# A change to a kernel

A Trainium2 kernel in Tile. Each change is traced through the code before it is run; then its result is given, and at the end why.

## The inputs

From the reference program:

~~~python
D_MODEL = 1024
BATCH = 1
SEQ = 2048
DEPTH = 1
N_MIXERS = 2
N_MEM = 256
MEM_HEADS = 4
MEM_HD = 64
SB_HEADS = 12
SB_HD = 64
SB_BLOCK = 128
HG_HEADS = 6
HG_DK = 128
HG_DV = 128
HG_CHUNK = 64
D_FF = 4 * D_MODEL
D_MIX = SB_HEADS * SB_HD + MEM_HEADS * MEM_HD
SB_PROJ = 3 * SB_HEADS * SB_HD + MEM_HEADS * MEM_HD
HG_PROJ = 2 * HG_HEADS * HG_DK + 2 * HG_HEADS * HG_DV + MEM_HEADS * MEM_HD
N_LAYERS_A = (DEPTH + N_MIXERS - 1) // N_MIXERS
N_LAYERS_B = (DEPTH + N_MIXERS - 2) // N_MIXERS
DN_ALPHA = (2 * DEPTH) ** 0.25
DN_BETA = (8 * DEPTH) ** -0.25
LN_EPS = 1e-5
RMS_EPS = 1e-6
kernel_name = "hybrid_stickbreak_hgrn2_memxattn_deepnorm"
_drawn_inputs = setup_inputs
def setup_inputs(seed: int = 0) -> dict:
    key = jax.random.key(seed)
    ks = jax.random.split(key, 16)
    d_hg = HG_HEADS * HG_DK
    nrm = jax.random.normal
    return {
        "x": nrm(ks[0], (BATCH, SEQ, D_MODEL), jnp.float32),
        "mem": nrm(ks[1], (BATCH, N_MEM, D_MODEL), jnp.float32),
        "w_in_sb": nrm(ks[2], (N_LAYERS_A, D_MODEL, SB_PROJ), jnp.float32) * D_MODEL ** -0.5,
        "w_in_hg": nrm(ks[3], (N_LAYERS_B, D_MODEL, HG_PROJ), jnp.float32) * D_MODEL ** -0.5,
        "w_mem_kv": nrm(ks[4], (DEPTH, D_MODEL, 2 * MEM_HEADS * MEM_HD), jnp.float32) * D_MODEL ** -0.5,
        "lower_bounds": 1.0 + 0.1 * nrm(ks[5], (DEPTH, d_hg), jnp.float32),
        "hg_norm_g": 1.0 + 0.05 * nrm(ks[6], (N_LAYERS_B, HG_HEADS * HG_DV), jnp.float32),
        "w_out": nrm(ks[7], (DEPTH, D_MIX, D_MODEL), jnp.float32) * (D_MIX ** -0.5 * DN_BETA),
        "ln_mix_g": 1.0 + 0.05 * nrm(ks[8], (DEPTH, D_MODEL), jnp.float32),
        "ln_mix_b": 0.02 * nrm(ks[9], (DEPTH, D_MODEL), jnp.float32),
        "w_up": nrm(ks[10], (DEPTH, D_MODEL, D_FF), jnp.float32) * D_MODEL ** -0.5,
        "w_down": nrm(ks[11], (DEPTH, D_FF, D_MODEL), jnp.float32) * (D_FF ** -0.5 * DN_BETA),
        "ln_ffn_g": 1.0 + 0.05 * nrm(ks[12], (DEPTH, D_MODEL), jnp.float32),
        "ln_ffn_b": 0.02 * nrm(ks[13], (DEPTH, D_MODEL), jnp.float32),
    }
def setup_inputs(seed=0):
    import zlib
    import numpy as np
    out = dict(_drawn_inputs(seed))
    spreads = {}
    factors = {'ln_mix_b': 2.728, 'ln_ffn_b': 2.755}
    for name, (base, spread) in spreads.items():
        noise = np.random.default_rng([zlib.crc32(name.encode()), seed]).standard_normal(out[name].shape)
        drawn = base * np.exp(spread * noise) if base else spread * noise
        out[name] = __import__('jax').numpy.asarray(drawn.astype(out[name].dtype))
    for name, factor in factors.items():
        out[name] = (out[name] * factor).astype(out[name].dtype)
    return out
~~~

## The kernel

This version passes the check below.

~~~python
import math
from contextlib import ExitStack, nullcontext
import concourse.bass as bass
import concourse.tile as tile
from concourse import mybir
from concourse.masks import make_identity
from concourse._compat import with_exitstack
F32 = mybir.dt.float32
F16 = mybir.dt.float16
BF16 = mybir.dt.bfloat16
AF = mybir.ActivationFunctionType
ALU = mybir.AluOpType
AX = mybir.AxisListType
P = 128
C = 512
HD = 64
ALPHA = 2.0 ** 0.25
EPS = 1e-5
SX = 2.0 ** 5
SW = 2.0 ** 11
SP = 2.0 ** 14
SH = 2.0 ** 2
SD = 2.0 ** 12
ISQ = 1.0 / SW
SCORE = HD ** -0.5 / (SX * SX)
ISSUE = mybir.DependencyInfo(mybir.DependencyClass.NoSync, mybir.DependencyReason.DATA)
MASKED = -(2.0 ** 66)
@with_exitstack
def trunk_layer(ctx: ExitStack, tc: tile.TileContext, x, mem, w_in, w_kv, w_out,
                g1, b1, w_up, w_down, g2, b2, out):
    nc = tc.nc
    V, A, G, T = nc.vector, nc.scalar, nc.gpsimd, nc.tensor
    S, D = x.shape
    KT = D // P
    NM = mem.shape[0]
    NMB = NM // P
    MF = w_kv.shape[1] // 2
    SBW = (w_in.shape[1] - MF) // 3
    NP = SBW // P
    MP = MF // P
    NKO = w_out.shape[0] // P
    FF = w_up.shape[1]
    NF = FF // P
    NT = S // P
    NC = S // C
    TB = C // P
    NH = D // C
    HB = KT // 2
    sb = ctx.enter_context(tc.tile_pool(name="sb", bufs=1))
    banks = ExitStack()
    pools = {}
    def open_banks(**bufs):
        banks.close()
        pools["ps"] = banks.enter_context(tc.tile_pool(name="ps", bufs=1, space=bass.MemoryType.PSUM))
        pools["bufs"] = bufs
    ctx.callback(banks.close)
    open_banks(z=3, pt=2, av=1, pj=2)
    dr = ctx.enter_context(tc.tile_pool(name="dr", bufs=1, space=bass.MemoryType.DRAM))
    DMA_ROWS = [(h, i) for h in range(2) for i in (0, 1, 2, 3)]
    DMA_DIAG = [(h, 3) for h in range(2)]
    DMA_MEM = [0, 1, 2, 3]
    BY_FIRST = ((1, 4, 7), (2,))
    BY_LAST = ((), ())
    FIRSTN = 2
    BUFS = dict(X=16, g=14, st=3, ws=4, et=5, be=3, p2=6, tt=2, pw=4, g2=1)
    def sbt(tag, shape, dt, name):
        return sb.tile(shape, dt, tag=tag, name=name, bufs=BUFS[tag])
    def pst(tag, name):
        return pools["ps"].tile([P, C], F32, tag=tag, name=name, bufs=pools["bufs"][tag])
    free_banks = [("pj",)]
    bank_i = [0]
    def pst_any(name):
        bank_i[0] += 1
        return pst(free_banks[0][bank_i[0] % len(free_banks[0])], name)
    idf = sb.tile([P, P], F32, name="idf")
    make_identity(nc, idf)
    idb = sb.tile([P, P], BF16, name="idb")
    make_identity(nc, idb)
    mask = sb.tile([P, P], BF16, name="mask")
    G.memset(mask, MASKED)
    G.affine_select(out=mask, in_=mask, pattern=[[1, P]], compare_op=ALU.is_ge, fill=0.0,
                    base=0, channel_multiplier=-1)
    zero = sb.tile([P, 1], F32, name="zero")
    V.memset(zero, 0.0)
    NCT = 3
    cts = []
    for i in range(NCT):
        ct = sb.tile([P, C + 1], F32, name=f"ct{i}")
        V.memset(ct[:, C:C + 1], 1.0)
        cts.append(ct)
    ct_i = [0]
    hot = [0]
    def split_w(w, src, scale, on_pool):
        if on_pool:
            V.tensor_scalar(src, src, scale, None, ALU.mult)
            V.tensor_copy(w[:, 0, :], src)
            G.tensor_tensor(w[:, 1, :], src, w[:, 0, :], ALU.subtract)
        else:
            A.activation(w[:, 0, :], src, AF.Copy, scale=scale)
            V.scalar_tensor_tensor(w[:, 1, :], src, scale, w[:, 0, :], ALU.mult, ALU.subtract)
        return w
    def early():
        return tc.high_priority() if hot[0] else nullcontext()
    def load_cols(w, c0, name, on_pool=True):
        s = sbt("st", [P, KT, P], F32, name + "s")
        with early():
            nc.sync.dma_start(s, w[:, c0:c0 + P].rearrange("(k p) f -> p k f", p=P))
            wt = split_w(sbt("ws", [P, 2, D], F16, name), s.rearrange("p k f -> p (k f)"), SW, on_pool)
        return wt.rearrange("p j (k f) -> p j k f", f=P)
    def load_cols2(w, c0, name):
        hi = sbt("ws", [P, KT, 2 * P], F16, name + "h")
        lo = sbt("ws", [P, KT, 2 * P], F16, name + "l")
        for i in range(2):
            ks = slice(i * HB, (i + 1) * HB)
            s = sbt("st", [P, HB, 2 * P], F32, f"{name}s{i}")
            with early():
                nc.sync.dma_start(s, w[i * HB * P:(i + 1) * HB * P, c0:c0 + 2 * P].rearrange("(k p) f -> p k f", p=P))
                V.tensor_scalar(s, s, SW, None, ALU.mult)
                V.tensor_copy(hi[:, ks, :], s)
                G.tensor_tensor(lo[:, ks, :], s, hi[:, ks, :], ALU.subtract)
        return hi, lo
    trail = []
    pace = {}
    def mark(ins, cost):
        trail.append(((trail[-1][0] if trail else 0.0) + cost, ins))
    def set_pace(total, lead):
        pace.clear()
        if trail and total:
            pace.update(marks=list(trail), total=total, lead=lead, done=0.0, at=0)
    def paced(ins, cost):
        if not pace:
            return
        marks = pace["marks"]
        want = (pace["done"] / pace["total"] - pace["lead"]) * marks[-1][0]
        pace["done"] += cost
        if want <= 0:
            return
        while pace["at"] + 1 < len(marks) and marks[pace["at"] + 1][0] <= want:
            pace["at"] += 1
        tc.add_manual_dep(ins.ins, marks[pace["at"]][1].ins.name, ISSUE, reason="paced")
    def split_ps(hi, lo, src, scale):
        with early():
            A.activation(hi, src, AF.Copy, scale=scale)
            V.scalar_tensor_tensor(lo, src, scale, hi, ALU.mult, ALU.subtract)
    xT = {}
    def make_xT(store, src_tiles, c, nm):
        for h in range(2):
            for j in range(2):
                t = sbt("X", [P, HB, C], F16, f"{nm}{j}{c}_{h}")
                for k in range(HB):
                    store[c, j, h * HB + k] = t[:, k, :]
            for k in range(h * HB, (h + 1) * HB):
                pt = pst("pt", f"xt{c}_{k}")
                for i in range(TB):
                    T.transpose(pt[:, i * P:(i + 1) * P], src_tiles[i][:, k * P:(k + 1) * P], idf)
                split_ps(store[c, 0, k], store[c, 1, k], pt, SX)
    def xs(store, c, j, k, sl=slice(0, C)):
        return store[c, j, k][:, sl]
    PASSES = ((0, 0), (0, 1), (1, 0))
    def stack_pairs(dst_a, dst_b, t):
        nc.sync.dma_start(dst_a[0:HD], t[0:HD, 0, :])
        nc.sync.dma_start(dst_a[HD:P], t[0:HD, 1, :])
        nc.sync.dma_start(dst_b[0:HD], t[HD:P, 0, :])
        nc.sync.dma_start(dst_b[HD:P], t[HD:P, 1, :])
    mT = []
    kvm = []
    def mem_load():
        kvm.append(sbt("g", [P, 2, 2 * MP * NM], F16, "kvm"))
        memt = []
        for m in range(NMB):
            t = sbt("st", [P, D], F32, f"mem{m}")
            nc.sync.dma_start(t, mem[m * P:(m + 1) * P, :])
            memt.append(t)
        mT.extend(sbt("ws", [P, KT, NM], F16, f"mT{j}") for j in range(2))
        for k2 in range(KT // 2):
            pt = pst("pt", f"mt{k2}")
            for kk in range(2):
                for m in range(NMB):
                    T.transpose(pt[:, kk * NM + m * P:kk * NM + (m + 1) * P],
                                memt[m][:, (2 * k2 + kk) * P:(2 * k2 + kk + 1) * P], idf)
            ptv = pt.rearrange("p (k m) -> p k m", m=NM)
            split_ps(mT[0][:, 2 * k2:2 * k2 + 2, :], mT[1][:, 2 * k2:2 * k2 + 2, :], ptv, SX)
    def km():
        return kvm[0][:, 0].rearrange("p (h m) -> p h m", m=NM)
    def vm():
        return kvm[0][:, 1].rearrange("p (m h j f) -> p m h j f", m=NMB, h=MP, j=2)
    def mem_keys(hp, wt):
        pp = pst_any(f"kmp{hp}")
        n = 0
        for k in range(KT):
            for a, b in PASSES:
                T.matmul(pp[:, :NM], lhsT=wt[:, a, k, :], rhs=mT[b][:, k, :], start=n == 0, stop=n == 3 * KT - 1)
                n += 1
        t = sbt("tt", [P, 2, C], F16, f"kmt{hp}")
        split_ps(t[:, 0, :NM], t[:, 1, :NM], pp[:, :NM], ISQ)
        stack_pairs(km()[:, 2 * hp, :], km()[:, 2 * hp + 1, :], t[:, :, :NM])
    def mem_values(hp, wt):
        pp = pst_any(f"vmp{hp}")
        for m in range(NMB):
            n = 0
            for k in range(KT):
                for a, b in PASSES:
                    T.matmul(pp[:, m * P:(m + 1) * P], lhsT=mT[b][:, k, m * P:(m + 1) * P], rhs=wt[:, a, k, :],
                             start=n == 0, stop=n == 3 * KT - 1)
                    n += 1
        ppv = pp[:, :NM].rearrange("p (m f) -> p m f", m=NMB)
        split_ps(vm()[:, :, hp, 0, :], vm()[:, :, hp, 1, :], ppv, ISQ)
    kv_work = [(mem_keys, hp, hp * P, f"wkm{hp}") for hp in range(MP)]
    kv_work += [(mem_values, hp, MF + hp * P, f"wvm{hp}") for hp in range(MP)]
    def mem_kv():
        mem_load()
        for fn, hp, c0, nm in kv_work:
            fn(hp, load_cols(w_kv, c0, nm))
            yield
    def load_x(c):
        xtile = []
        for i in range(c * TB, (c + 1) * TB):
            t = sbt("g", [P, D], F32, f"x{i}")
            nc.sync.dma_start(t, x[i * P:(i + 1) * P, :])
            xtile.append(t)
        make_xT(xT, xtile, c, "xT")
    def proj_cols(wt, c, name):
        pp = pst_any(name)
        n = 0
        for a, b in PASSES:
            for k in range(KT):
                mm = T.matmul(pp, lhsT=wt[:, a, k, :], rhs=xs(xT, c, b, k), start=n == 0, stop=n == 3 * KT - 1)
                if k == 0:
                    paced(mm, KT * C)
                n += 1
        return pp
    def q_chunk(wt, c, name):
        pp = proj_cols(wt, c, "p" + name)
        t = sbt("tt", [P, 2, C], F16, "t" + name)
        split_ps(t[:, 0, :], t[:, 1, :], pp, ISQ)
        q = sbt("g", [P, 4, C], F16, name)
        for h in range(2):
            for d in range(2):
                nc.sync.dma_start(q[d * HD:(d + 1) * HD, 2 * h:2 * h + 2, :], t[h * HD:(h + 1) * HD, :, :])
        return q
    mix = [dr.tile([TB, P, NKO, 2, P], F16, name=f"mix{c}") for c in range(NC)]
    def store_mix(av, c, ko, name):
        t = sbt("p2", [P, TB, 2, P], F16, name)
        avv = av.rearrange("p (t n) -> p t n", n=P)
        with tc.high_priority():
            split_ps(t[:, :, 0, :], t[:, :, 1, :], avv, 1.0 / SP)
        nc.sync.dma_start(mix[c][:, :, ko, :, :].rearrange("t p j n -> p t j n"), t)
    rows_done = [0]
    rows_by = [BY_FIRST]
    def weights_T(dst, w, name, by_dma):
        n = w.shape[1] // P
        if by_dma:
            t = sbt("p2", [P, 2 * TB, P], F16, name)
            src = w.rearrange("p (n s) -> p n s", s=P)
            to = t
        else:
            pt = pst("pt", "p" + name)
            for i in range(n):
                mark(T.transpose(pt[:, i * P:(i + 1) * P], w[:, i * P:(i + 1) * P], idf), 2 * P)
            src = pt.rearrange("p (n s) -> p n s", s=P)[:, :n, :]
            to = dst
        hi, lo = to[:, 0:2 * n:2, :], to[:, 1:2 * n:2, :]
        if by_dma:
            r = rows_done[0] % 8
            rows_done[0] += 1
            if r in rows_by[0][0]:
                V.tensor_copy(hi, src)
            else:
                A.activation(hi, src, AF.Copy)
            (G if r in rows_by[0][1] else V).tensor_tensor(lo, src, hi, ALU.subtract)
        else:
            split_ps(hi, lo, src, 1.0)
        if by_dma:
            nc.sync.dma_start(dst[:, :2 * n, :], t[:, :2 * n, :].rearrange("p n s -> p (n s)"), transpose=True)
    def av_step(av, vv, pT, i0, first, last):
        for n, (a, b) in enumerate(PASSES):
            for h in range(2):
                mark(T.matmul(av[h * HD:(h + 1) * HD, i0 * P:].rearrange("p (t n) -> p t n", n=P), lhsT=vv(h, a),
                              rhs=pT(h, b)[:, i0:, :], start=first and n == 0, stop=last and n == 2), (C - i0 * P) / 2)
    def mem_attend():
        for hp in range(MP):
            wt = load_cols(w_in, 3 * SBW + hp * P, f"wqm{hp}")
            for c in range(NC):
                q = q_chunk(wt, c, f"qm{hp}_{c}")
                pT = sbt("pw", [P, TB, 2 * TB, P], F16, f"pm{hp}_{c}")
                for i in range(TB):
                    z = pst_any(f"zm{hp}_{c}_{i}")
                    for h in range(2):
                        for j in range(2):
                            T.matmul(z[:, h * NM:(h + 1) * NM], lhsT=q[:, 2 * h + j, i * P:(i + 1) * P],
                                     rhs=km()[:, 2 * hp + h, :], start=j == 0, stop=j == 1)
                    zv = z.rearrange("p (h m) -> p h m", h=2)
                    mx = sb.tile([P, 2], F32, name="mx", bufs=4)
                    V.tensor_reduce(mx, zv, axis=AX.X, op=ALU.max)
                    nmx = sb.tile([P, 2], F32, name="nmx", bufs=4)
                    V.tensor_scalar(nmx, mx, -SCORE, None, ALU.mult)
                    e = sbt("et", [P, C + 1], F32, f"em{hp}_{c}_{i}")
                    sm = sb.tile([P, 2], F32, name="sm", bufs=4)
                    for h in range(2):
                        A.activation(e[:, h * NM:(h + 1) * NM], zv[:, h, :], AF.Exp, bias=nmx[:, h:h + 1],
                                     scale=SCORE, accum_out=sm[:, h:h + 1])
                    rs = sb.tile([P, 2], F32, name="rs", bufs=4)
                    V.reciprocal(rs, sm)
                    for h in range(2):
                        V.tensor_scalar(e[:, h * NM:(h + 1) * NM], e[:, h * NM:(h + 1) * NM], rs[:, h:h + 1], SP,
                                        ALU.mult, ALU.mult)
                    weights_T(pT[:, i], e[:, :C], f"w{hp}_{c}_{i}", i in DMA_MEM)
                av = pst_any(f"avm{hp}_{c}")
                for m in range(NMB):
                    av_step(av, lambda h, j: vm()[:, m, hp, j, h * HD:(h + 1) * HD],
                            lambda h, j: pT[:, :, 2 * (h * NMB + m) + j, :], 0, m == 0, m == NMB - 1)
                store_mix(av, c, NP + hp, f"mm{hp}_{c}")
                yield
    kk, qq, vv = {}, {}, {}
    def proj_v(g):
        w = load_cols2(w_in, 2 * SBW + 2 * g * P, f"wv{g}")
        for c in range(NC):
            if c % 2 == 0:
                for ip in range(2):
                    vv[2 * g + ip, c // 2] = sbt("g", [P, 2 * TB, 2, P], F16, f"v{2 * g + ip}_{c}")
            for i2 in range(TB // 2):
                pp = pst_any(f"vp{g}_{c}_{i2}")
                for ii in range(2):
                    i = 2 * i2 + ii
                    n = 0
                    for a, b in PASSES:
                        for k in range(KT):
                            mm = T.matmul(pp[:, ii * 2 * P:(ii + 1) * 2 * P],
                                          lhsT=xs(xT, c, b, k, slice(i * P, (i + 1) * P)), rhs=w[a][:, k, :],
                                          start=n == 0, stop=n == 3 * KT - 1)
                            if k == 0:
                                paced(mm, KT * 2 * P)
                            n += 1
                ppv = pp.rearrange("p (t q f) -> p t q f", t=2, q=2)
                i = (c % 2) * TB + 2 * i2
                for ip in range(2):
                    vt = vv[2 * g + ip, c // 2]
                    split_ps(vt[:, i:i + 2, 0, :], vt[:, i:i + 2, 1, :], ppv[:, :, ip, :], ISQ)
                yield
    def proj_qk(p):
        wk = load_cols(w_in, SBW + p * P, f"wk{p}")
        wq = load_cols(w_in, p * P, f"wq{p}")
        kk[p] = [sbt("g", [P, S], F16, f"k{p}_{h}") for h in range(2)]
        for c in range(NC):
            pp = proj_cols(wk, c, f"kp{p}_{c}")
            t = sbt("tt", [P, 2, C], F16, f"kt{p}_{c}")
            split_ps(t[:, 0, :], t[:, 1, :], pp, ISQ)
            stack_pairs(kk[p][0][:, c * C:(c + 1) * C], kk[p][1][:, c * C:(c + 1) * C], t)
            yield
            qq[p, c] = q_chunk(wq, c, f"q{p}_{c}")
            yield
    def attend(p, c):
        if True:
            av = pst("av", f"av{p}_{c}")
            carry = None
            for pc in range(c, -1, -1):
                diag = pc == c
                pT = [sbt("pw", [P, TB, 2 * TB, P], F16, f"w{p}_{c}_{pc}_{h}") for h in range(2)]
                came, carry = carry, sb.tile([P, 2 * TB], F32, name="carry", bufs=3)
                for h in range(2):
                    for i in range(TB):
                        W = (i + 1) * P if diag else C
                        nm = f"{p}_{c}_{pc}_{i}_{h}"
                        z = pst("z", "z" + nm)
                        for j in range(2):
                            mark(T.matmul(z[:, :W], lhsT=qq[p, c][:, 2 * h + j, i * P:(i + 1) * P],
                                          rhs=kk[p][h][:, pc * C:pc * C + W], start=j == 0,
                                          stop=j == 1 and not diag), W)
                        if diag:
                            T.matmul(z[:, W - P:W], lhsT=idb, rhs=mask, start=False, stop=True)
                        ct = cts[ct_i[0] % NCT]
                        ct_i[0] += 1
                        A.activation(ct[:, C - W:C], z[:, :W], AF.Sigmoid, scale=-SCORE)
                        be = sbt("be", [P, C], F32, "b" + nm)
                        A.activation(be[:, :W], z[:, :W], AF.Sigmoid, scale=SCORE)
                        et = sbt("et", [P, C + 1], F32, "e" + nm)
                        init = SP if diag else came[:, h * TB + i:h * TB + i + 1]
                        V.tensor_tensor_scan(et[:, W::-1], ct[:, C:(C - W - 1 if W < C else None):-1],
                                             zero[:, 0:1].broadcast_to([P, W + 1]), init, ALU.mult, ALU.add)
                        if pc > 0:
                            V.tensor_copy(carry[:, h * TB + i:h * TB + i + 1], et[:, 0:1])
                        G.tensor_tensor(et[:, 1:W + 1], be[:, :W], et[:, 1:W + 1], ALU.mult)
                        weights_T(pT[h][:, i], et[:, 1:W + 1], "t" + nm,
                                  (h, i) in (DMA_DIAG if diag else DMA_ROWS))
                for sblk in range(TB):
                    vt = vv[p, pc // 2]
                    sv = (pc % 2) * TB + sblk
                    av_step(av, lambda h, j: vt[:, sv, j, h * HD:(h + 1) * HD], lambda h, j: pT[h][:, :, 2 * sblk + j, :],
                            sblk if diag else 0, diag and sblk == 0, pc == 0 and sblk == TB - 1)
            store_mix(av, c, p, f"m{p}_{c}")
    gb = {}
    def load_gb(g, b, tiles):
        for nm, t, k in (("g", g, 0), ("b", b, 1)):
            for n in range(NH):
                gb[nm, n] = tiles[n][k]
                nc.sync.dma_start(gb[nm, n], t[n * C:(n + 1) * C].rearrange("(o d) -> o d", o=1).broadcast_to([P, C]))
    def ln_stats(mv, r, name):
        st = sb.tile([P, NH, 6], F32, name="lnst", bufs=3)
        for n in range(NH):
            V.bn_stats(st[:, n, :], r[:, n * C:(n + 1) * C])
        V.bn_aggr(mv, st)
    def ln_rstd(mv, n, eps):
        ve = sb.tile([P, TB], F32, name="lnve", bufs=4)[:, :n]
        V.tensor_scalar(ve, mv[:, :, 1], eps, None, ALU.add)
        sd = sb.tile([P, TB], F32, name="lnsd", bufs=4)[:, :n]
        A.activation(sd, ve, AF.Sqrt)
        rs = sb.tile([P, TB], F32, name="lnrs", bufs=4)[:, :n]
        V.reciprocal(rs, sd)
        t = sb.tile([P, TB], F32, name="lnt", bufs=4)[:, :n]
        V.tensor_tensor(t, rs, rs, ALU.mult)
        V.tensor_tensor(t, t, ve, ALU.mult)
        V.tensor_scalar(t, t, -0.5, 1.5, ALU.mult, ALU.add)
        V.tensor_tensor(rs, rs, t, ALU.mult)
        return rs
    def ln_apply(r, mean, rstd, late):
        nb = sb.tile([P, 1], F32, name="lnnb", bufs=4)
        V.tensor_scalar(nb, mean, rstd, -1.0, ALU.mult, ALU.mult)
        A.activation(r, r, AF.Identity, bias=nb, scale=rstd)
        for n in range(NH):
            sl = r[:, n * C:(n + 1) * C]
            G.tensor_tensor(sl, sl, gb["g", n], ALU.mult)
            (G if late > n else V).tensor_tensor(sl, sl, gb["b", n], ALU.add)
    wo = []
    def load_wout():
        for k in range(NKO):
            s = sbt("st", [P, D], F32, f"wo{k}s")
            nc.sync.dma_start(s, w_out[k * P:(k + 1) * P, :])
            w = sbt("X", [P, 2, D], F16, f"wo{k}")
            wo.append(split_w(w, s, SW, True))
    acc = {}
    x1 = dr.tile([NT, P, D], F32, name="x1")
    def out_proj_load(tb):
        c, i = divmod(tb, TB)
        mt = sbt("ws", [P, NKO, 2, P], F16, f"mx{tb}")
        nc.sync.dma_start(mt, mix[c][i])
        acc[tb] = sbt("X" if tb < NT // 2 else "g", [P, D], F32, f"acc{tb}")
        nc.sync.dma_start(acc[tb], x[tb * P:(tb + 1) * P, :])
        return mt
    def out_proj(c, loaded=None):
        mv = sb.tile([P, TB, 2], F32, name="mv", bufs=2)
        for i in range(TB):
            tb = c * TB + i
            mt = loaded[i] if loaded else out_proj_load(tb)
            a = acc[tb]
            for n in range(NH):
                pp = pst_any(f"op{tb}_{n}")
                m = 0
                for ka, kb in PASSES:
                    for k in range(NKO):
                        mm = T.matmul(pp, lhsT=mt[:, k, ka, :], rhs=wo[k][:, kb, n * C:(n + 1) * C],
                                      start=m == 0, stop=m == 3 * NKO - 1)
                        if k == 0:
                            paced(mm, NKO * C)
                        m += 1
                sl = a[:, n * C:(n + 1) * C]
                with early():
                    V.scalar_tensor_tensor(sl, sl, ALPHA * SX * SW, pp, ALU.mult, ALU.add)
            ln_stats(mv[:, i, :], a, f"s{tb}")
            yield
        rs = ln_rstd(mv, TB, EPS * (SX * SW) ** 2)
        for i in range(TB):
            tb = c * TB + i
            ln_apply(acc[tb], mv[:, i, 0:1], rs[:, i:i + 1], 0)
            if tb >= NT // 2:
                nc.sync.dma_start(x1[tb], acc[tb])
    GROUP = 2
    LEAD = 0.1
    LEAD2 = -0.1
    NFP = FF // (2 * P)
    A11, A12, A22, S1, S2, S3, S4 = range(7)
    B11, B21, B22, T1, T2, T3, T4 = range(7)
    A21, B12 = S1, T1
    def split_sb(hi, lo, src, scale):
        with early():
            A.activation(hi, src, AF.Copy, scale=scale)
            V.scalar_tensor_tensor(lo, src, scale, hi, ALU.mult, ALU.subtract)
    def left_operands(half, rows, bank, tiles):
        c0, c1 = 2 * half, 2 * half + 1
        for n, s in enumerate((A11, S2, S1, A12, S3, A22, S4)):
            nm = f"op{half}_{s}"
            if n % 2:
                tiles[s] = sbt("pw", [P, TB, 2 * HB, P], F16, nm)
            else:
                tiles[s] = [sbt("g", [P, TB, HB, P], F16, f"{nm}_{j}") for j in range(2)]
        def put(s, i, src):
            if isinstance(tiles[s], list):
                pt = pst(bank, f"ot{half}_{s}_{i}")
                for k in range(HB):
                    T.transpose(pt[:, k * P:(k + 1) * P], src[:, k * P:(k + 1) * P], idf)
                split_ps(tiles[s][0][:, i], tiles[s][1][:, i], pt.rearrange("p (k n) -> p k n", n=P), SX)
                return
            t = sbt("p2", [P, 2, C], F16, f"ot{half}_{s}_{i}")
            split_sb(t[:, 0], t[:, 1], src, SX)
            with early():
                nc.sync.dma_start(tiles[s][:, i], t.rearrange("p j c -> p (j c)"), transpose=True)
        for i in range(TB):
            a0, a1 = rows(c0, i), rows(c1, i)
            tmp = [sbt(tag, [P, C], F32, f"os{half}_{i}_{n}") for n, tag in enumerate(("be", "et", "be", "et"))]
            put(A11, i, a0[:, :C])
            with early():
                V.tensor_tensor(tmp[0], a1[:, :C], a1[:, C:], ALU.add)
                V.tensor_tensor(tmp[1], tmp[0], a0[:, :C], ALU.subtract)
            put(S2, i, tmp[1])
            put(S1, i, tmp[0])
            put(A12, i, a0[:, C:])
            with early():
                G.tensor_tensor(tmp[2], a0[:, :C], a1[:, :C], ALU.subtract)
            put(S3, i, tmp[2])
            put(A22, i, a1[:, C:])
            with early():
                G.tensor_tensor(tmp[3], a0[:, C:], tmp[1], ALU.subtract)
            put(S4, i, tmp[3])
            yield
    def operand(tiles, s, j, k):
        return tiles[s][j][:, :, k, :] if isinstance(tiles[s], list) else tiles[s][:, :, j * HB + k, :]
    def right_sums(b11, b12, b21, b22, view, name):
        def diff(x, y, n):
            t = view(sbt("p2", [P, C], F32, f"t{n}_{name}"))
            G.tensor_tensor(t, x, y, ALU.subtract)
            return t
        t1 = diff(b12, b11, 1)
        t2 = diff(b22, t1, 2)
        t3 = diff(b22, b12, 3)
        t4 = diff(b21, t2, 4)
        return t1, t2, t3, t4
    def up(half, fp, ops, hl, wr, g, plain):
        nm = f"{half}_{fp}"
        raw = []
        for i in range(2):
            t = sbt("st", [P, HB, 2 * P], F32, f"wu{nm}_{i}")
            nc.sync.dma_start(t, w_up[i * HB * P:(i + 1) * HB * P, fp * 2 * P:(fp + 1) * 2 * P]
                              .rearrange("(k p) f -> p k f", p=P))
            raw.append(t)
        b11, b12 = raw[0][:, :, :P], raw[0][:, :, P:]
        b21, b22 = raw[1][:, :, :P], raw[1][:, :, P:]
        t1, t2, t3, t4 = right_sums(b11, b12, b21, b22, lambda t: t.rearrange("p (k f) -> p k f", f=P), nm)
        def right(*srcs):
            n = len(srcs)
            t = sbt("ws" if n == 2 else "p2", [P, n, 2, HB, P], F16, f"rt{nm}")
            for i, s in enumerate(srcs):
                split_sb(t[:, i, 0], t[:, i, 1], s, SW)
            return [t[:, i] for i in range(n)]
        r11, rt2 = right(b11, t2)
        rt1, r21 = right(t1, b21)
        rt3, rt4 = right(t3, t4)
        r22, = right(b22)
        def prod(bank, s, r, start):
            bv = bank.rearrange("p (t n) -> p t n", n=P)
            n = 0
            for a, b in PASSES:
                for k in range(HB):
                    T.matmul(bv, lhsT=r[:, a, k, :], rhs=operand(ops, s, b, k), start=start and n == 0,
                             stop=n == 3 * HB - 1, skip_group_check=not start)
                    n += 1
        def activate(t, s, src=None):
            A.activation(t, t if src is None else src, AF.Relu, scale=math.sqrt(SH) / (SX * SW))
            if s is not None:
                A.activation(hl[s][:, g, 0, :], t, AF.Square)
            A.activation(t, t, AF.Square)
            if s is not None:
                V.tensor_tensor(hl[s][:, g, 1, :], t, hl[s][:, g, 0, :], ALU.subtract)
        def put(s, t):
            split_sb(hl[s][:, g, 0, :], hl[s][:, g, 1, :], t, 1.0)
        def sums(h11, h12, h21, h22):
            s1 = sbt("be", [P, C], F32, f"s1_{nm}")
            V.tensor_tensor(s1, h21, h22, ALU.add)
            put(S1, s1)
            s2 = sbt("et", [P, C], F32, f"s2_{nm}")
            V.tensor_tensor(s2, s1, h11, ALU.subtract)
            put(S2, s2)
            V.tensor_tensor(h21, h11, h21, ALU.subtract)
            put(S3, h21)
            V.tensor_tensor(h12, h12, s2, ALU.subtract)
            put(S4, h12)
        ba = pst("bk", f"upa{nm}")
        bb = pst("bk", f"upb{nm}")
        bc = pst("bk", f"upc{nm}")
        prod(ba, A11, r11, True)
        u1 = sbt("be", [P, C], F32, f"u1_{nm}")
        A.activation(u1, ba, AF.Copy)
        prod(bb, S2, rt2, True)
        u2 = sbt("et", [P, C], F32, f"u2_{nm}")
        V.tensor_tensor(u2, bb, u1, ALU.add)
        prod(bc, S1, rt1, True)
        prod(ba, A12, r21, False)
        h11 = sbt("be", [P, C], F32, f"r_{nm}")
        activate(h11, A11, ba)
        prod(bb, S3, rt3, False)
        u3 = sbt("et", [P, C], F32, f"u3_{nm}")
        V.tensor_tensor(u3, bb, u1, ALU.add)
        V.tensor_tensor(u3, bc, u3, ALU.add)
        prod(bb, A22, rt4, False)
        V.tensor_tensor(u1, bb, u1, ALU.add)
        prod(bc, S4, r22, False)
        V.tensor_tensor(u2, bc, u2, ALU.add)
        activate(u3, A22)
        activate(u1, A21 if plain else None)
        activate(u2, A12)
        if not plain:
            sums(h11, u2, u1, u3)
        rows = []
        for f in range(2 * fp, 2 * fp + 2):
            t = sbt("st", [P, D], F32, f"wd{nm}_{f}")
            nc.sync.dma_start(t, w_down[f * P:(f + 1) * P, :])
            rows.append(t)
        b11, b12, b21, b22 = (r[:, n * C:(n + 1) * C] for r in rows for n in range(2))
        ts = (b12,) if plain else right_sums(b11, b12, b21, b22, lambda t: t, "d" + nm)
        for s, t in zip((B11, B21, B22, T1, T2, T3, T4), (b11, b21, b22) + ts):
            split_sb(wr[s][:, g, 0, :], wr[s][:, g, 1, :], t, SD)
    def down(half, n, hl, wr, first, plain):
        c0, c1 = 2 * half, 2 * half + 1
        done = []
        def prod(i, bank, s, r, start):
            m = 0
            for g in range(n):
                for a, b in PASSES:
                    mm = T.matmul(bank, lhsT=hl[s][:, g, a, i * P:(i + 1) * P], rhs=wr[r][:, g, b, :],
                                  start=start and m == 0, stop=m == 3 * n - 1, skip_group_check=not start)
                    if plain and start and m == 0 and len(done) > 3:
                        tc.add_manual_dep(mm.ins, done[-4].ins.name, ISSUE, reason="bank by bank")
                    m += 1
            done.append(mm)
        def add(i, c, h, t, u):
            sl = acc[c * TB + i][:, h * C:(h + 1) * C]
            if first:
                V.scalar_tensor_tensor(sl, sl, ALPHA * SH * SD, t, ALU.mult, ALU.add)
            else:
                V.tensor_tensor(sl, sl, t, ALU.add)
            if u is not None:
                G.tensor_tensor(sl, sl, u, ALU.add)
        if plain:
            for i in range(TB):
                for c, ak in ((c0, (A11, A12)), (c1, (A21, A22))):
                    for h, bk in enumerate(((B11, B21), (B12, B22))):
                        bank = pst("bk", f"dn{half}_{i}_{c}_{h}")
                        prod(i, bank, ak[0], bk[0], True)
                        prod(i, bank, ak[1], bk[1], False)
                        add(i, c, h, bank, None)
                yield
            return
        for i0 in range(0, TB, 2):
            u1 = {}
            for i in (i0, i0 + 1):
                ba = pst("bk", f"dna{half}_{i}")
                prod(i, ba, A11, B11, True)
                u1[i] = sbt("tt", [P, C], F32, f"v1_{half}_{i}")
                A.activation(u1[i], ba, AF.Copy)
                prod(i, ba, A12, B21, False)
                add(i, c0, 0, ba, None)
            for i in (i0, i0 + 1):
                nm = f"{half}_{i}"
                bb = pst("bk", f"dnb{nm}")
                bc = pst("bk", f"dnc{nm}")
                prod(i, bb, S2, T2, True)
                u2 = sbt("et", [P, C], F32, f"v2_{nm}")
                V.tensor_tensor(u2, bb, u1[i], ALU.add)
                prod(i, bc, S1, T1, True)
                prod(i, bb, S3, T3, False)
                u3 = sbt("be", [P, C], F32, f"v3_{nm}")
                V.tensor_tensor(u3, bb, u1[i], ALU.add)
                add(i, c1, 1, bc, u3)
                prod(i, bc, S4, B22, False)
                add(i, c0, 1, bc, u2)
                prod(i, bb, A22, T4, False)
                add(i, c1, 0, bb, u1[i])
            yield
            yield
    def finish(tbs):
        n = len(tbs)
        mv = sb.tile([P, 2, 2], F32, name="mv2", bufs=3)[:, :n]
        for j, tb in enumerate(tbs):
            ln_stats(mv[:, j, :], acc[tb], f"f{tb}")
        rs = ln_rstd(mv, n, EPS * (SH * SD) ** 2)
        for j, tb in enumerate(tbs):
            a = acc[tb]
            if tb < NT // 2 or tb % TB < TB - 1:
                ln_apply(a, mv[:, j, 0:1], rs[:, j:j + 1], 2 if tb < NT // 2 else 1)
                nc.sync.dma_start(out[tb * P:(tb + 1) * P, :], a)
                continue
            for h in range(NH):
                sl = a[:, h * C:(h + 1) * C]
                V.scalar_tensor_tensor(sl, sl, mv[:, j, 0:1], gb["g", h], ALU.subtract, ALU.mult)
                V.scalar_tensor_tensor(sl, sl, rs[:, j:j + 1], gb["b", h], ALU.mult, ALU.add)
                nc.sync.dma_start(out[tb * P:(tb + 1) * P, h * C:(h + 1) * C], sl)
    def fill(units, n):
        while n > 0 and units:
            try:
                next(units[0])
                n -= 1
            except StopIteration:
                units.pop(0)
    UNIT = 3 * KT * C
    last = [NP - 2, NP - 1]
    DQ = 1
    LEAD1 = 0.3
    gens = {f"q{p}": proj_qk(p) for p in range(NP)}
    gens.update({f"v{g}": proj_v(g) for g in range(NP // 2)})
    gens["kv"] = mem_kv()
    gens["mem"] = mem_attend()
    PLAN = ((("q1", 8), ("v1", 4)), (("v1", 4), ("q2", 8)), (("q3", 8), ("v2", 4)),
            (("v2", 4), ("kv", 4), ("mem", 8), ("q4", 2 * DQ), ("q5", 2 * DQ)))
    def work(plan, lead):
        hot[0] = 1
        set_pace(sum(n for k, n in plan) * UNIT, lead)
        for k, n in plan:
            fill([gens[k]], n)
        pace.clear()
        hot[0] = 0
    load_x(0)
    for p in range(NP - 2):
        trail.clear()
        for c in range(NC):
            if p == 0:
                if c > 0:
                    hot[0] = 1
                    load_x(c)
                fill([gens["v0"]], 2)
                fill([gens["q0"]], 2)
                hot[0] = 0
            attend(p, c)
        work(PLAN[p], LEAD)
    gbt = [sbt("ws", [P, D], F32, f"gb1_{n}") for n in range(NH)]
    load_gb(g1, b1, [(t[:, :C], t[:, C:]) for t in gbt])
    load_wout()
    rows_by[0] = BY_LAST
    trail.clear()
    for c in range(NC):
        if c >= DQ:
            work([(f"q{p}", 2) for p in last], LEAD1)
        for p in last:
            attend(p, c)
    hot[0] = 1
    set_pace((NC - 1) * TB * NH * 3 * NKO * C, LEAD2)
    for c in range(NC - 1):
        fill([out_proj(c)], 99)
    pace.clear()
    loaded = [out_proj_load((NC - 1) * TB + i) for i in range(TB)]
    ops = {}
    fill([left_operands(0, lambda c, i: acc[c * TB + i], "pt", ops)], 99)
    hot[0] = 0
    free_banks[0] = ("pj", "z")
    fill([out_proj(NC - 1, loaded)], 99)
    open_banks(bk=8)
    gtt = sbt("g2", [P, C], F32, "gb2")
    def x1_rows(c, i):
        t = sbt("st", [P, D], F32, f"xr{c}_{i}")
        nc.sync.dma_start(t, x1[c * TB + i])
        return t
    for half in range(NC // 2):
        if half == 0:
            load_gb(g2, b2, [(cts[0][:, :C], cts[1][:, :C]), (cts[2][:, :C], gtt)])
        for f0 in range(0, NFP, GROUP):
            fps = range(f0, min(f0 + GROUP, NFP))
            hl = [sbt("X", [P, GROUP, 2, C], F16, f"hl{half}_{f0}_{s}") for s in range(7)]
            wr = [sbt("g", [P, GROUP, 2, C], F16, f"wr{half}_{f0}_{s}") for s in range(7)]
            last = fps[-1] == NFP - 1
            for g, fp in enumerate(fps):
                up(half, fp, ops, hl, wr, g, last)
                if half > 0 and fp == 0:
                    for tb in range(2 * half * TB, 2 * (half + 1) * TB):
                        if tb % 2 == 0:
                            finish([tb - 2 * TB, tb - 2 * TB + 1])
                        acc[tb] = sbt("X", [P, D], F32, f"acc{tb}")
                        nc.sync.dma_start(acc[tb], x1[tb])
            work = down(half, len(fps), hl, wr, f0 == 0, last)
            behind = None
            if last and half + 1 < NC // 2:
                ops = {}
                behind = left_operands(half + 1, x1_rows, "bk", ops)
            for i, _ in enumerate(work):
                if behind:
                    next(behind)
                elif last:
                    with tc.high_priority():
                        finish([(2 * half + 1) * TB + i, 2 * half * TB + i])
            if behind:
                fill([behind], 99)
_INS = ['x', 'mem', 'w_in_sb', 'w_mem_kv', 'w_out', 'ln_mix_g', 'ln_mix_b', 'w_up', 'w_down', 'ln_ffn_g', 'ln_ffn_b']
_OUTS = [((1, 2048, 1024), 'float32')]
def kernel(**inputs):
    import numpy as _np
    import concourse.bacc as _bacc
    import concourse.tile as _tile
    from concourse import mybir as _mybir
    from concourse.bass_utils import run_bass_kernel_spmd as _run
    nc = _bacc.Bacc("TRN2", target_bir_lowering=False, num_devices=1, dynamic_dma_scratch_size=1024)
    arrays, args = {}, []
    for name in _INS:
        a = _np.ascontiguousarray(inputs[name])
        arrays[f"in_{name}_dram"] = a
        args.append(nc.dram_tensor(f"in_{name}_dram", a.shape, _mybir.dt.from_np(a.dtype), kind="ExternalInput").ap())
    for i, (shape, dtype) in enumerate(_OUTS):
        dt = _mybir.dt.from_np(_np.dtype(dtype))
        args.append(nc.dram_tensor(f"out_{i}_dram", shape, dt, kind="ExternalOutput").ap())
    with _tile.TileContext(nc, schedule_with_timeline_sim=True) as tc:
        trunk_layer(tc, *[a[0] for a in args])
    r = _run(nc, [arrays], core_ids=[0])
    got = tuple(r.results[0][f"out_{i}_dram"] for i in range(len(_OUTS)))
    return got[0]
~~~

## The check

Each version is built for the chip and then run in the instruction-level simulator with its race detector on. The run must end, and the outputs must be finite and agree with the reference within bounds. A version can fail by a data race, a semaphore race, a deadlock, NaN or inf, wrong values, a read of memory that it has not written, or a refusal by the build. The simulator fills memory that was never written with NaN and refuses most reads of bytes that still belong to an earlier tile. Tile gives a tile its slot at its first write; tiles of one tag take their slots in the order in which the code first writes them, while other ready work may be reordered; a deadlock over slots is found when the kernel is built. The race detector takes semaphore waits and drains, with what follows from them, as order. Queue order serves between TensorE's matmuls and transposes, except in the row-tile case below; on another engine it does not order a compute instruction's write after an earlier compute instruction's read, whatever the distance. It also counts as data races, when nothing orders them, two engines on one PSUM bank and 32-partition quadrant, reads included; two matmuls from different row tiles of one tiling mode into one bank and quadrant; and two Pool instructions in which different Q7 cores both read or both write the same 16 partitions, the cores being counted from each operand's start partition. A wait on an engine's compute instruction covers its earlier compute instructions. Most reads of SBUF or PSUM bytes last written under another tensor's name are refused, padding included.

## Change 1, to the kernel above

~~~diff
--- before.py
+++ after.py
@@ -1,5 +1,6 @@
 import math
 from contextlib import ExitStack, nullcontext
+from itertools import chain
 import concourse.bass as bass
 import concourse.tile as tile
 from concourse import mybir
@@ -284,7 +285,7 @@
                 q = q_chunk(wt, c, f"qm{hp}_{c}")
                 pT = sbt("pw", [P, TB, 2 * TB, P], F16, f"pm{hp}_{c}")
                 for i in range(TB):
-                    z = pst_any(f"zm{hp}_{c}_{i}")
+                    z = pst("z", f"zm{hp}_{c}_{i}")
                     for h in range(2):
                         for j in range(2):
                             T.matmul(z[:, h * NM:(h + 1) * NM], lhsT=q[:, 2 * h + j, i * P:(i + 1) * P],
@@ -695,10 +696,11 @@
     LEAD1 = 0.3
     gens = {f"q{p}": proj_qk(p) for p in range(NP)}
     gens.update({f"v{g}": proj_v(g) for g in range(NP // 2)})
-    gens["kv"] = mem_kv()
-    gens["mem"] = mem_attend()
+    gens["mem"] = chain(mem_kv(), mem_attend())
+    MEMAT = {(p, c): 1 for p in (0, 1, 2) for c in range(NC)}
+    MEMHOT = 0
     PLAN = ((("q1", 8), ("v1", 4)), (("v1", 4), ("q2", 8)), (("q3", 8), ("v2", 4)),
-            (("v2", 4), ("kv", 4), ("mem", 8), ("q4", 2 * DQ), ("q5", 2 * DQ)))
+            (("v2", 4), ("q4", 2 * DQ), ("q5", 2 * DQ)))
     def work(plan, lead):
         hot[0] = 1
         set_pace(sum(n for k, n in plan) * UNIT, lead)
@@ -717,6 +719,9 @@
                 fill([gens["v0"]], 2)
                 fill([gens["q0"]], 2)
                 hot[0] = 0
+            hot[0] = MEMHOT
+            fill([gens["mem"]], MEMAT.get((p, c), 0))
+            hot[0] = 0
             attend(p, c)
         work(PLAN[p], LEAD)
     gbt = [sbt("ws", [P, D], F32, f"gb1_{n}") for n in range(NH)]
~~~

### Trace

**Step 1. The hunks.**
- Hunk 1 imports `chain`. It touches no buffer.
- Hunk 2 changes the score bank in `mem_attend` from `pst_any` (tag `pj`, 2 banks) to `pst("z", ...)` (tag `z`, 3 banks). Shape stays [P, C] F32.
- Hunk 3 merges `mem_kv()` and `mem_attend()` into one generator `gens["mem"]`, adds `MEMAT` and `MEMHOT = 0`, and drops `("kv", 4), ("mem", 8)` from `PLAN[3]`.
- Hunk 4 runs one unit of `gens["mem"]` before `attend(p, c)` for p = 0, 1, 2. Tags touched earlier than before include `g`, `st`, `ws`, `pt`, `tt`, `pj`, `z`, `et`, `pw`, `p2`.

**Step 2. Does the unit count come out?**
MF = 256 and MP = 2, so `kv_work` has 4 entries and `mem_kv` yields 4 times. `mem_attend` yields MP * NC = 8 times. `MEMAT` gives 3 * 4 = 12 units. Units 1 to 4 (keys 0, keys 1, values 0, values 1) fall at p = 0, units 5 to 8 (hp = 0) at p = 1, units 9 to 12 (hp = 1) at p = 2. Nothing in either generator follows its last yield, so no work is lost. `gens["kv"]` is named nowhere else; `PLAN[3]` no longer lists it. The count closes.

**Step 3. Are the mem units' inputs written first in code order?**
Unit 1 calls `mem_load`, which writes `mT` from `mem` and needs no `xT`. Unit 5 is at p = 1, c = 0 and its `q_chunk(wt, c, ...)` reads `xT[0]`; by unit 8 it reads `xT[3]`. All four chunks were loaded by the end of p = 0. `kvm` is complete after unit 4, before unit 5 reads `km()`. The mix stores go to `mix[c]` column NP + hp, and `out_proj_load` reads it much later. No unwritten read appears in this order.

**Step 4. The `z` bank.**
Each mem score bank gets four matmuls in two column halves; each half's group is start then stop before the next half starts, so the clearing of written-bits by the second `start` does not damage a running sum. Its readers are `V.tensor_reduce` and two `A.activation` calls on one bank, which Tile orders because it serializes two engines on one bank of a tensor. Tag `z` has 3 banks, and each is released after its readers. Shape and dtype match the tag. This hunk holds on its own.

**Step 5. Where does `mT` get its slots?**
`mT.extend(sbt("ws", [P, KT, NM], F16, ...) for j in range(2))` takes two `ws` slots, and `BUFS` gives `ws=4`. At p = 0, c = 0 the code before it runs `fill([gens["v0"]], 2)` and `fill([gens["q0"]], 2)`.
- `proj_v(0)` opens with `load_cols2`, which writes `wv0h` and `wv0l`: slots 1 and 2.
- `proj_qk(0)` opens with two `load_cols`, writing `wk0` and `wq0`: slots 3 and 4.

Then the mem unit writes `mT0`, the fifth `ws` tile. Which of the four has been released by then?

`proj_v` yields TB // 2 = 2 times per chunk, 8 in all. Two are taken per c, so `w[a][:, k, :]` is read at c = 0, 1, 2 and last at c = 3. `proj_qk` yields twice per chunk, also 8, so `wk` is read by `proj_cols(wk, c, ...)` and `wq` by `q_chunk(wq, c, ...)` at every c, last at c = 3. A tile is released only after all of its accessors. So no `ws` slot frees until the c = 3 projections at p = 0 have run.

**Step 6. Can the c = 3 projections run ahead of `mT0`?**
Ready work may be reordered, so a stalled write of `mT0` alone need not stop them. What they require is `xT[1]` to `xT[3]`, made by `load_x(c)` later in the code. Those tiles are tested tag by tag.

Tag `pt` has 2 banks (`open_banks(z=3, pt=2, av=1, pj=2)`). In `mem_load`, k2 runs 0 to 3:
- k2 = 0: transposes write bank `mt0`; `split_ps(mT[0][:, 0:2, :], ...)` reads it and is the first write of `mT0`. It waits for a `ws` slot, so `mt0` stays held.
- k2 = 1: transposes may fill `mt1`; its split also writes `mT`, so it waits too.
- k2 = 2: `mt2` needs a `pt` bank. Both are held. It waits.

Tiles of one tag are first written in code order. Behind `mt2` and `mt3` in tag `pt` come the `weights_T` banks of `attend(0, 0)`, then `xt1_0` of `make_xT` for chunk 1. So `xt1_0` cannot be written, `xT[1]` is never made, and `v0` and `q0` at c = 1 cannot run, let alone c = 3.

The cycle: `mT0` waits for a release of `wv0h`, `wv0l`, `wk0` or `wq0`; each waits for its c = 3 reader; that waits for `xT[3]`; that waits for `pt` banks queued behind `mt2`; `mt2` waits for the release of `mt0`, whose reader is the write of `mT0`.

**Step 7. Is there a second ring, and does priority break either?**
Tag `g`: `kvm` is requested in `mem_load`, but its first write is `stack_pairs` at the end of `mem_keys(0)`, which needs `mT`. The next `g` tiles in code order after it are x4 to x7 of `load_x(1)`, again required for `xT[1]`. The same circle closes through `g`, without PSUM.
`hot[0] = 1` before `load_x(c)` only wraps the splits in `tc.high_priority()`; the transposes in `make_xT` that first write `xt1_0` and the x DMAs are outside it, and the order of first writes within a tag holds in any case. `MEMHOT = 0` raises nothing.

**Step 8. Why the removed placement matters here.**
In the old `PLAN[3]`, `("v2", 4)` ran first and finished `proj_v(2)`, and `q3` was exhausted in `PLAN[2]`, so all `ws` weights had seen their last reader before `mT` was written. The move takes that condition away. The later units at p = 1 and p = 2 run after the previous `work` left half-consumed `v1` or `v2` weights, so they are crowded too, but the schedule never gets that far.

**Step 9. Weighing.**
Steps 2 to 4 find nothing wrong with data, banks or coverage. Steps 5 to 7 find a slot cycle that holds on every schedule, since it rests only on slot counts, last readers and in-tag order. It concerns waiting on slots, not lack of space, as no tag grew. The forecast is that the build finds a deadlock at p = 0, c = 0, on the first write of `mT0`.

Verdict before the run: it deadlocks (chance of passing: 4 in 100).

### Result

The version deadlocked.

~~~text
DeadlockException: Deadlock detected!
Tile wkm1s_818 (needed by I-819, InstDMACopy from kernel.py::108) is waiting for a slot of tag 'st' of pool 'sb' (bufs=3); all of that tag's slots are held by mem0_357, mem1_359, wkm0s_391.
Tile mT0_361 (needed by I-368, InstActivation from kernel.py::144) is waiting for a slot of tag 'ws' of pool 'sb' (bufs=4); all of that tag's slots are held by wk0_279, wq0_285, wv0h_157, wv0l_158.
Tile mt2_377 (needed by I-378, InstMatmult from kernel.py::180) is waiting for a slot of tag 'pt' of pool 'ps' (bufs=2); all of that tag's slots are held by mt0_363, mt1_370.
Tile e0_0_0_2_1_528 (needed by I-529, InstTensorScalarPtr from kernel.py::379) is waiting for a slot of tag 'et' of pool 'sb' (bufs=5); all of that tag's slots are held by e0_0_0_0_0_440, e0_0_0_0_1_499, e0_0_0_1_0_454, e0_0_0_1_1_513, e0_0_0_2_0_469.
If the tiles on a line above must be live at the same time, raise bufs= for their tag or give some of them another tag.
  line 800, in kernel: with _tile.TileContext(nc, schedule_with_timeline_sim=True) as tc:
~~~

## Trying a fix

Steps 5 and 6 found it: mT0_361 waits in ws behind wk0_279, wq0_285, wv0h_157 and wv0l_158, while mt2_377 waits behind mt0_363 and mt1_370. The MEMAT line must place mem_kv where three ws slots are free: p = 2, since at p = 1 v1 holds two.

~~~diff
--- before.py
+++ after.py
@@ -698,5 +698,5 @@
     gens.update({f"v{g}": proj_v(g) for g in range(NP // 2)})
     gens["mem"] = chain(mem_kv(), mem_attend())
-    MEMAT = {(p, c): 1 for p in (0, 1, 2) for c in range(NC)}
+    MEMAT = {(p, c): p - 1 for p in (2, 3) for c in range(NC)}
     MEMHOT = 0
     PLAN = ((("q1", 8), ("v1", 4)), (("v1", 4), ("q2", 8)), (("q3", 8), ("v2", 4)),
~~~

At p = 2, v1 and q2 are exhausted, so mT and one kv weight take three ws slots. At p = 3, v2 holds two and wqm one. The units are 4 + 8 = 12. Tag g holds ten tiles at p = 2 plus kvm, and at most twelve of fourteen with a mem query at p = 3. The st and et waits should vanish with the ring. The remaining risk is a race in the new interleaving with attend, which Tile's tracking should order. Chance of passing: 90 in 100.

The patched version passed the check.

The run confirms that the program builds and passes the check with `mem_kv` at p = 2 and `mem_attend` at p = 3; it was not run on a chip. It does not single out the `z` hunk. The patch cures the fault and adds no ordering edge. It gives up memory work beside `attend` at p = 0 and 1. The try's "must place" is too strict: p = 2 is not the only place that the `MEMAT` line can give. Before `attend(0, 3)` the code has already issued every `load_x` and all units of `v0` and `q0`, so no reader of a `ws` weight stands after that point. Another place for `mem_kv` is between `("q1", 8)` and `("v1", 4)` in `PLAN[0]`, where the same holds. The place before `attend(0, 3)` was not run.

## Why change 1 failed

A tile takes its slot at its first write, in code order within a tag, and frees it after its last accessor. The part on the first write and the order within a tag comes from the check's setup, and the rule is seen in the build's message. It decides the case because the weights' last readers needed tiles whose first writes came later, behind the memory unit's own. Before the change, these lines were protected by `("kv", 4)` standing after `("v2", 4)` in `PLAN[3]`, when every `load_x` was done and no `ws` weight had a reader left.

On a chip. The build stops while the instructions are being ordered, so no program exists and nothing reaches a chip.

The trace in hindsight. Steps 5 and 6 decided it. Step 8 is false in "The later units at p = 1 and p = 2 run after the previous `work` left half-consumed `v1` or `v2` weights": at p = 1 only `v1` is half used, and at p = 2 nothing is, since `PLAN[1]` finishes `v1` and `v2` starts in `PLAN[2]`. That is what lets the patched version start `mem_kv` at p = 2. The second ring of step 7, through `g`, is not named in the message; the patched version does not have it, because `kvm` is first written after every `load_x`. Step 7 alone, without the `pt` ring, was not run. The patched version keeps `pst("z", ...)`, which agrees with step 4 in the simulator, though no run tested that hunk alone.

To carry over. When a unit of work is moved earlier in the code, list for each tag it writes which tiles hold the slots and where their last readers stand. Then check whether those readers need a tile whose first write comes, in any tag that the unit also writes, after one of the unit's own. Such a tile waits for the unit's tile even while its tag has a free slot, as `g` shows in step 7.
